# Scheduling of the residual norms beside the last FFN group: which list they join and when that list is emptied

A Trainium2 kernel in Tile, reviewed for correctness before it was run.

## The reference

~~~python
import jax, jax.numpy as jnp
from jax import lax
import numpy as np
D_MODEL = 1024
BATCH = 1
SEQ = 1024
DEPTH = 1
DEC_BATCH = 8
DEC_SEQ = 8
PAST_LEN = 2048
PAGE_SIZE = 128
FOX_HEADS = 8
FOX_HEAD_DIM = 64
GLA_HEADS = 4
GLA_KEY_DIM = 64
GLA_VAL_DIM = 128
GLA_GATE_RANK = 16
GLA_GATE_TAU = 16.0
GLA_CHUNK = 64
Q_BLOCK = 128
FFN_DIM = 2752
NORM_EPS = 1e-6
PROJ_SIZES = (
    FOX_HEADS * FOX_HEAD_DIM,
    FOX_HEADS * FOX_HEAD_DIM,
    FOX_HEADS * FOX_HEAD_DIM,
    FOX_HEADS,
    GLA_HEADS * GLA_KEY_DIM,
    GLA_HEADS * GLA_KEY_DIM,
    GLA_HEADS * GLA_VAL_DIM,
    GLA_HEADS * GLA_VAL_DIM,
    GLA_GATE_RANK,
)
PROJ_WIDTH = sum(PROJ_SIZES)
MIX_WIDTH = FOX_HEADS * FOX_HEAD_DIM + GLA_HEADS * GLA_VAL_DIM
kernel_name = 'fox_gla_parallel_heads_macaron_step'
def rmsnorm(x, g):
    x32 = x.astype(jnp.float32)
    y = x32 * lax.rsqrt(jnp.mean(x32 * x32, axis=-1, keepdims=True) + NORM_EPS)
    return (y * g.astype(jnp.float32)).astype(x.dtype)
def swiglu(x, w_gu, w_down):
    gate, up = jnp.split(x @ w_gu, 2, axis=-1)
    return (jax.nn.silu(gate) * up) @ w_down
def macaron_half(x, g_pre, w_gu, w_down, g_post):
    return x + 0.5 * rmsnorm(swiglu(rmsnorm(x, g_pre), w_gu, w_down), g_post)
def project(u, w_in, b_f, w_a2, b_a):
    B, T, _ = u.shape
    z = u @ w_in
    offs = np.cumsum(PROJ_SIZES)[:-1].tolist()
    fq, fk, fv, ff, gq, gk, gv, gg, ga = jnp.split(z, offs, axis=-1)
    fq = fq.reshape(B, T, FOX_HEADS, FOX_HEAD_DIM)
    fk = fk.reshape(B, T, FOX_HEADS, FOX_HEAD_DIM)
    fv = fv.reshape(B, T, FOX_HEADS, FOX_HEAD_DIM)
    logf = jax.nn.log_sigmoid((ff + b_f).astype(jnp.float32))
    gq = gq.astype(jnp.float32).reshape(B, T, GLA_HEADS, GLA_KEY_DIM) * (GLA_KEY_DIM ** -0.5)
    gk = gk.astype(jnp.float32).reshape(B, T, GLA_HEADS, GLA_KEY_DIM)
    gv = gv.astype(jnp.float32).reshape(B, T, GLA_HEADS, GLA_VAL_DIM)
    gg = gg.reshape(B, T, GLA_HEADS, GLA_VAL_DIM)
    log_a = jax.nn.log_sigmoid((ga @ w_a2 + b_a).astype(jnp.float32)) / GLA_GATE_TAU
    log_a = log_a.reshape(B, T, GLA_HEADS, GLA_KEY_DIM)
    return fq, fk, fv, logf, gq, gk, gv, gg, log_a
def merge(fox_o, gla_o, gla_g, g_gla, w_o):
    B, T = fox_o.shape[:2]
    gla_o = rmsnorm(gla_o, g_gla).astype(fox_o.dtype) * jax.nn.silu(gla_g)
    mix = jnp.concatenate([fox_o.reshape(B, T, -1), gla_o.reshape(B, T, -1)], axis=-1)
    return mix @ w_o
def fox_prompt(q, k, v, logf):
    B, T, H, D = q.shape
    c = jnp.swapaxes(jnp.cumsum(logf, axis=1), 1, 2)
    k_pos = jnp.arange(T)
    scale = D ** -0.5
    def block(i):
        start = i * Q_BLOCK
        qb = lax.dynamic_slice_in_dim(q, start, Q_BLOCK, axis=1)
        cb = lax.dynamic_slice_in_dim(c, start, Q_BLOCK, axis=2)
        s = (jnp.einsum('bqhd,bkhd->bhqk', qb, k).astype(jnp.float32) * scale
             + cb[..., :, None] - c[..., None, :])
        mask = (start + jnp.arange(Q_BLOCK))[:, None] >= k_pos[None, :]
        p = jax.nn.softmax(jnp.where(mask, s, -jnp.inf), axis=-1).astype(v.dtype)
        return jnp.einsum('bhqk,bkhd->bqhd', p, v)
    o = lax.map(block, jnp.arange(T // Q_BLOCK))
    return jnp.moveaxis(o, 0, 1).reshape(B, T, H, D)
def fox_sample(q, k, v, logf, pool_k, pool_v, pool_logf, page_table):
    DB, S, H, D = q.shape
    P = page_table.shape[1] * PAGE_SIZE
    pk = pool_k[page_table].reshape(DB, P, H, D)
    pv = pool_v[page_table].reshape(DB, P, H, D)
    plf = pool_logf[page_table].reshape(DB, P, H).astype(jnp.float32)
    rev = lax.cumsum(plf, axis=1, reverse=True)
    after = jnp.concatenate([rev[:, 1:], jnp.zeros_like(rev[:, :1])], axis=1)
    cn = jnp.swapaxes(jnp.cumsum(logf, axis=1), 1, 2)
    scale = D ** -0.5
    s_past = (jnp.einsum('bqhd,bkhd->bhqk', q, pk).astype(jnp.float32) * scale
              + cn[..., :, None] + jnp.swapaxes(after, 1, 2)[:, :, None, :])
    s_new = (jnp.einsum('bqhd,bkhd->bhqk', q, k).astype(jnp.float32) * scale
             + cn[..., :, None] - cn[..., None, :])
    causal = jnp.tril(jnp.ones((S, S), dtype=bool))
    s_new = jnp.where(causal, s_new, -jnp.inf)
    p = jax.nn.softmax(jnp.concatenate([s_past, s_new], axis=-1), axis=-1).astype(v.dtype)
    return (jnp.einsum('bhqk,bkhd->bqhd', p[..., :P], pv)
            + jnp.einsum('bhqk,bkhd->bqhd', p[..., P:], v))
def gla_chunk(q, k, v, log_a, s0):
    L = q.shape[1]
    b = jnp.cumsum(log_a, axis=1)
    o_inter = jnp.einsum('blhk,bhkv->blhv', q * jnp.exp(b), s0)
    causal = jnp.tril(jnp.ones((L, L), dtype=bool))
    diff = b[:, :, None] - b[:, None, :]
    decay = jnp.exp(jnp.where(causal[None, :, :, None, None], diff, -jnp.inf))
    attn = jnp.einsum('bthk,bshk,btshk->bhts', q, k, decay)
    o_intra = jnp.einsum('bhts,bshv->bthv', attn, v)
    b_last = b[:, -1]
    k_dec = k * jnp.exp(b_last[:, None] - b)
    s_new = jnp.exp(b_last)[..., None] * s0 + jnp.einsum('blhk,blhv->bhkv', k_dec, v)
    return o_inter + o_intra, s_new
def gla_prompt(q, k, v, log_a):
    B, T, H, K = q.shape
    nc = T // GLA_CHUNK
    def to_chunks(a):
        return jnp.moveaxis(a.reshape((B, nc, GLA_CHUNK) + a.shape[2:]), 1, 0)
    def step(s, xs):
        o, s_new = gla_chunk(xs[0], xs[1], xs[2], xs[3], s)
        return s_new, o
    s0 = jnp.zeros((B, H, K, GLA_VAL_DIM), jnp.float32)
    s_fin, o = lax.scan(step, s0, (to_chunks(q), to_chunks(k), to_chunks(v), to_chunks(log_a)))
    return jnp.moveaxis(o, 0, 1).reshape(B, T, H, GLA_VAL_DIM), s_fin
def setup_inputs(seed: int = 0) -> dict:
    key = jax.random.key(seed)
    ks = jax.random.split(key, 32)
    n_pages = PAST_LEN // PAGE_SIZE
    used = DEC_BATCH * n_pages
    n_pool = used + max(1, used // 4)
    def w(k, shape, fan_in):
        return jax.random.normal(k, (DEPTH,) + shape, jnp.float32) * (fan_in ** -0.5)
    def gain(k, n):
        return 1.0 + 0.05 * jax.random.normal(k, (DEPTH, n), jnp.float32)
    x_prompt = jax.random.normal(ks[0], (BATCH, SEQ, D_MODEL), jnp.float32)
    x_sample = jax.random.normal(ks[1], (DEC_BATCH, DEC_SEQ, D_MODEL), jnp.float32)
    cache_k = jax.random.normal(ks[2], (DEPTH, n_pool, PAGE_SIZE, FOX_HEADS, FOX_HEAD_DIM), jnp.float32)
    cache_v = jax.random.normal(ks[3], (DEPTH, n_pool, PAGE_SIZE, FOX_HEADS, FOX_HEAD_DIM), jnp.float32)
    logf_logit = float(np.log(PAST_LEN)) + 2.0 + 0.5 * jax.random.normal(
        ks[4], (DEPTH, n_pool, PAGE_SIZE, FOX_HEADS), jnp.float32)
    cache_logf = jax.nn.log_sigmoid(logf_logit)
    state_gla = 0.5 * jax.random.normal(ks[5], (DEPTH, DEC_BATCH, GLA_HEADS, GLA_KEY_DIM, GLA_VAL_DIM), jnp.float32)
    page_table = jax.random.permutation(ks[6], n_pool)[:used].reshape(DEC_BATCH, n_pages).astype(jnp.int32)
    return {
        'x_prompt': x_prompt,
        'x_sample': x_sample,
        'cache_k': cache_k,
        'cache_v': cache_v,
        'cache_logf': cache_logf,
        'state_gla': state_gla,
        'page_table': page_table,
        'ffn1_norm_pre': gain(ks[7], D_MODEL),
        'ffn1_w_gu': w(ks[8], (D_MODEL, 2 * FFN_DIM), D_MODEL),
        'ffn1_w_down': w(ks[9], (FFN_DIM, D_MODEL), FFN_DIM),
        'ffn1_norm_post': gain(ks[10], D_MODEL),
        'mix_norm_pre': gain(ks[11], D_MODEL),
        'w_in': w(ks[12], (D_MODEL, PROJ_WIDTH), D_MODEL),
        'b_forget': jax.random.uniform(ks[13], (DEPTH, FOX_HEADS), jnp.float32, 1.0, 5.0),
        'w_gate_up': w(ks[14], (GLA_GATE_RANK, GLA_HEADS * GLA_KEY_DIM), GLA_GATE_RANK),
        'b_gate': 0.1 * jax.random.normal(ks[15], (DEPTH, GLA_HEADS * GLA_KEY_DIM), jnp.float32),
        'gla_norm': gain(ks[16], GLA_VAL_DIM),
        'w_out': w(ks[17], (MIX_WIDTH, D_MODEL), MIX_WIDTH),
        'mix_norm_post': gain(ks[18], D_MODEL),
        'ffn2_norm_pre': gain(ks[19], D_MODEL),
        'ffn2_w_gu': w(ks[20], (D_MODEL, 2 * FFN_DIM), D_MODEL),
        'ffn2_w_down': w(ks[21], (FFN_DIM, D_MODEL), FFN_DIM),
        'ffn2_norm_post': gain(ks[22], D_MODEL),
    }
def reference(x_prompt, x_sample, cache_k, cache_v, cache_logf, state_gla, page_table,
              ffn1_norm_pre, ffn1_w_gu, ffn1_w_down, ffn1_norm_post,
              mix_norm_pre, w_in, b_forget, w_gate_up, b_gate, gla_norm, w_out, mix_norm_post,
              ffn2_norm_pre, ffn2_w_gu, ffn2_w_down, ffn2_norm_post):
    hp = x_prompt
    hs = x_sample
    kp_l, vp_l, fp_l, sp_l = [], [], [], []
    ks_l, vs_l, fs_l, ss_l = [], [], [], []
    for l in range(DEPTH):
        hp = macaron_half(hp, ffn1_norm_pre[l], ffn1_w_gu[l], ffn1_w_down[l], ffn1_norm_post[l])
        fq, fk, fv, lf, gq, gk, gv, gg, la = project(rmsnorm(hp, mix_norm_pre[l]), w_in[l],
                                                     b_forget[l], w_gate_up[l], b_gate[l])
        fo = fox_prompt(fq, fk, fv, lf)
        go, s_p = gla_prompt(gq, gk, gv, la)
        hp = hp + rmsnorm(merge(fo, go, gg, gla_norm[l], w_out[l]), mix_norm_post[l])
        hp = macaron_half(hp, ffn2_norm_pre[l], ffn2_w_gu[l], ffn2_w_down[l], ffn2_norm_post[l])
        kp_l.append(fk.astype(cache_k.dtype))
        vp_l.append(fv.astype(cache_v.dtype))
        fp_l.append(lf.astype(cache_logf.dtype))
        sp_l.append(s_p.astype(state_gla.dtype))
        hs = macaron_half(hs, ffn1_norm_pre[l], ffn1_w_gu[l], ffn1_w_down[l], ffn1_norm_post[l])
        fq, fk, fv, lf, gq, gk, gv, gg, la = project(rmsnorm(hs, mix_norm_pre[l]), w_in[l],
                                                     b_forget[l], w_gate_up[l], b_gate[l])
        fo = fox_sample(fq, fk, fv, lf, cache_k[l], cache_v[l], cache_logf[l], page_table)
        go, s_s = gla_chunk(gq, gk, gv, la, state_gla[l].astype(jnp.float32))
        hs = hs + rmsnorm(merge(fo, go, gg, gla_norm[l], w_out[l]), mix_norm_post[l])
        hs = macaron_half(hs, ffn2_norm_pre[l], ffn2_w_gu[l], ffn2_w_down[l], ffn2_norm_post[l])
        ks_l.append(fk.astype(cache_k.dtype))
        vs_l.append(fv.astype(cache_v.dtype))
        fs_l.append(lf.astype(cache_logf.dtype))
        ss_l.append(s_s.astype(state_gla.dtype))
    new_k_prompt = jnp.stack(kp_l, 0)
    new_v_prompt = jnp.stack(vp_l, 0)
    new_logf_prompt = jnp.stack(fp_l, 0)
    new_gla_prompt = jnp.stack(sp_l, 0)
    new_k_sample = jnp.stack(ks_l, 0)
    new_v_sample = jnp.stack(vs_l, 0)
    new_logf_sample = jnp.stack(fs_l, 0)
    new_gla_sample = jnp.stack(ss_l, 0)
    return (hp, hs, new_k_prompt, new_v_prompt, new_logf_prompt, new_gla_prompt,
            new_k_sample, new_v_sample, new_logf_sample, new_gla_sample)
_drawn_inputs = setup_inputs
def setup_inputs(seed=0):
    import zlib
    import numpy as np
    out = dict(_drawn_inputs(seed))
    spreads = {}
    factors = {'cache_logf': 8.0, 'ffn2_norm_post': 3.575}
    for name, (base, spread) in spreads.items():
        noise = np.random.default_rng([zlib.crc32(name.encode()), seed]).standard_normal(out[name].shape)
        drawn = base * np.exp(spread * noise) if base else spread * noise
        out[name] = __import__('jax').numpy.asarray(drawn.astype(out[name].dtype))
    for name, factor in factors.items():
        out[name] = (out[name] * factor).astype(out[name].dtype)
    return out
~~~

## The kernel before

This version deadlocked:

~~~text
DeadlockException: Deadlock detected!
Tile x_3915_25218 (needed by I-25220, InstDMACopy from kernel.py::425) is waiting for a slot of tag 'x' of pool 'R' (bufs=4); all of that tag's slots are held by x_3908_25158, x_3909_25160, x_3910_25162, x_3911_25164.
Tile nrows_3919_25255 (needed by I-25256, InstMatmult from kernel.py::305) is waiting for a slot of tag 'rows' of pool 'ps5' (bufs=1); all of that tag's slots are held by nrows_3897_25102.
Tile mm_3922_25308 (needed by I-25309, InstMatmult from kernel.py::177) is waiting for a slot of tag 'mm' of pool 'pm' (bufs=3); all of that tag's slots are held by mm_3917_25228, mm_3920_25266, mm_3921_25301.
If the tiles on a line above must be live at the same time, raise bufs= for their tag or give some of them another tag.
  line 1853, in kernel: with tile.TileContext(nc) as tc:
~~~

Parts that the change does not touch are left out, as marked.

~~~python
from contextlib import ExitStack
import numpy as np
import concourse.bass as bass
import concourse.tile as tile
from concourse import mybir
from concourse.masks import make_identity
F32 = mybir.dt.float32
F32R = mybir.dt.float32r
I32 = mybir.dt.int32
U8 = mybir.dt.uint8
AF = mybir.ActivationFunctionType
ALU = mybir.AluOpType
AX = mybir.AxisListType
PSUM = bass.MemoryType.PSUM
DRAM = bass.MemoryType.DRAM
P = 128
D = 1024
KB = 8
TP = 1024
TS = 64
T = TP + TS
HALF = 512
H1N = T - HALF
CH = [(0, 256), (256, 256), (512, 256), (768, 320)]
LASTN = 256
NHB = 22
HB_TAIL = 0
GROUPS = [[0, 1], [2, 3, 4, 5], [6, 7, 8, 9], [10, 11, 12, 13], [14, 15, 16, 17], [18, 19], [20, 21]]
GROUPS1 = [[0, 1, 2, 3], [4, 5, 6, 7], [8, 9, 10, 11], [12, 13, 14, 15], [16, 17, 18, 19], [20, 21]]
EPS = 1e-6
NW = 3
NRAWW = 2
NSUMS = 3
NCW = 320
NMM = 3
STEP = 2.0
DREDUCE = 6.0
DROWS = 2.0
COL = 0.42e-3
# ... lines 40 to 46 left out
def together(*gens):
    live = list(gens)
    while live:
        for g in list(live):
            if next(g, live) is live:
# ... lines 52 to 54 left out
class Sums:
# ... lines 56 to 60 left out
    def load(self, s):
        if self.first is self:
# ... lines 63 to 65 left out
            new = lambda tag: self.f.H.tile([P, 2 * h], F32, name=s.uid(tag), tag=tag, bufs=1)
            x, z = new("wx"), self.f.H.tile([P, 2 * h], F32, name=s.uid("wz"), tag="wz", bufs=2)
# ... lines 68 to 79 left out
class Feed:
# ... lines 81 to 85 left out
    def _raw(self):
# ... lines 87 to 91 left out
        t = s.W.tile([P, KB * P], F32, name=s.uid("wr"), tag="wraw", bufs=NRAWW)
# ... lines 93 to 99 left out
    def _split(self):
        s = self.step
        i = len(self.parts)
        while len(self.raws) <= i:
            self._raw()
        t, n = self.raws[i]
        req = self.reqs[i]
        place = None if isinstance(req, Sums) else req[1]
        if place is None:
            hi = s.W.tile([P, KB * P], F32R, name=s.uid("wh"), tag="whi", bufs=NW)
            lo = s.W.tile([P, KB * P], F32R, name=s.uid("wl"), tag="wlo", bufs=NW)
# ... lines 111 to 114 left out
    def pump(self, ahead=None):
        ahead = ahead or self.ahead
        while len(self.parts) < min(len(self.reqs), self.freed + ahead):
            self._split()
        while len(self.raws) < min(len(self.reqs), len(self.parts) + NRAWW):
            self._raw()
        while len(self.raws) < min(len(self.reqs), len(self.parts) + NSUMS) and isinstance(self.reqs[len(self.raws)], Sums):
            self._raw()
    def get(self):
        while len(self.parts) <= self.taken:
            self._split()
        self.taken += 1
# ... lines 127 to 136 left out
class Step:
    def __init__(self, ctx, tc, A, O):
        self.ctx, self.tc, self.nc, self.A, self.O = ctx, tc, tc.nc, A, O
        nc = self.nc
        self.const = ctx.enter_context(tc.tile_pool(name="const", bufs=1))
        self.dram = ctx.enter_context(tc.tile_pool(name="dram", bufs=1, space=DRAM))
        self.n = 0
        self.side, self.quick, self.bg, self.pend = [], [], [], []
        self.ncw, self.ssb, self.xb = NCW, 3, 2
        self.ready = set()
        self.kept, self.later = False, []
        self.last, self.pin = {}, True
        self.calm, self.haste = False, 0.0
        self.held = False
        self.rate = self.due = self.now = 0.0
        self.banks = dict(col=("col", 1), col2=("col", 1), rows=("rows", 1))
        cp = self.const
        self.ident = cp.tile([P, P], F32, name="ident")
        make_identity(nc, self.ident)
        self.ones = cp.tile([P, P], F32, name="ones")
        nc.vector.memset(self.ones, 1.0)
        self.mhalf = cp.tile([P, 4], F32, name="mhalf")
        nc.vector.memset(self.mhalf, -0.5)
        self.gain = cp.tile([P, 6, KB], F32, name="gain")
# ... lines 161 to 186 left out
    def tick(self, us):
        self.flush()
        self.now += us
        self.step_side()
        self.due += us * self.rate
        while self.due >= 1:
            self.due -= 1
            self.piece()
    def step_side(self, force=False):
        for q in list(self.quick) + self.side[:1]:
            if force or self.now >= q[1]:
                with ExitStack() as st:
# ... lines 199 to 201 left out
                if d is self:
                    (self.quick if q in self.quick else self.side).remove(q)
                else:
                    q[1] = self.now + (d or STEP)
    def beside(self, g, quick=False, begin=False):
        d = next(g, self) if begin else 0.0
        if d is not self:
            (self.quick if quick else self.side).append([g, self.now + (d or 0.0)])
    def piece(self):
        if self.bg and next(self.bg[0], self) is self:
            del self.bg[0]
    def in_calm(self):
        while self.kept and not self.calm:
            yield 1.0
    def drain(self, quick=False):
        self.flush()
        while self.quick or (self.side and not quick):
            self.step_side(True)
    def at(self, c0):
        return (*self.ua, c0) if c0 < HALF else (*self.ub, c0 - HALF)
    def mm(self, n):
        return self.pm.tile([P, 512], F32, name=self.uid("mm"), tag="mm", bufs=self.nmm)[:, :n]
# ... lines 224 to 227 left out
    def other(self, n):
        return self.px.tile([P, 512], F32, name=self.uid("mx"), tag="mx", bufs=3)[:, :n]
# ... lines 230 to 244 left out
    def square(self, yk, k, n, pool, sums):
        nc = self.nc
        if k < 2:
            sums.append(pool.tile([P, self.ncw], F32, name=self.uid("ss"), tag=f"ss{k}", bufs=self.ssb))
        sq = sums[k] if k < 2 else pool.tile([P, self.ncw], F32, name=self.uid("sq"), tag="sq", bufs=2)
# ... lines 250 to 256 left out
    def ptile(self, kind):
        tag, bufs = self.banks[kind]
        return self.ps.tile([P, 512], F32, name=self.uid("n" + kind), tag=tag, bufs=bufs)
# ... lines 260 to 266 left out
    def rms_quick(self, y, n, pool):
# ... lines 268 to 271 left out
        for k in range(KB):
            tag, bufs = [("ss0", self.ssb), ("ss1", self.ssb), ("sq", 2)][k // 3]
            t = pool.tile([P, self.ncw], F32, name=self.uid("sq"), tag=tag, bufs=bufs)[:, :n]
# ... lines 275 to 286 left out
    def rms_col(self, col, m, pool):
        nc = self.nc
        v = pool.tile([P, 4], F32, name=self.uid("nv"), tag="nv", bufs=6)
# ... lines 290 to 293 left out
    def stat(self, sums, n, pool, out):
        yield self.haste or DREDUCE
        out.append(self.rms(sums, n, pool, "col"))
    def rms_diag(self, vs, pool):
        m = vs.shape[-1]
        dg = pool.tile([P, (self.ncw + P - 1) // P, P], F32, name=self.uid("dg"), tag="dg", bufs=1)
# ... lines 300 to 306 left out
    def need(self, key):
        while key not in self.ready:
            self.step_side(True)
    def norm(self, y, y0, c0, n, pool, post=None, pre=None, v=None, key=None):
        nc = self.nc
# ... lines 312 to 317 left out
        if post:
            gi, res, out = post
            xs = []
            def fetch():
                k = 2 * len(xs)
                if k < KB:
                    xs.append(pool.tile([P, 2, self.ncw], F32, name=self.uid("x"), tag="x", bufs=self.xb))
                    nc.sync.dma_start(xs[-1][:, :, :n], res[:, k:k + 2, c0:c0 + n])
            for _ in range(self.xb):
                fetch()
        while not v:
            yield
        yield self.haste / 3 or 2.0
        dg = self.rms_diag(v[0], pool)
        yield self.haste / 3 or DROWS
        if post:
            rb = self.rms_rows(dg, n)
            self.held = self.haste > 0
            sums = []
            for k in range(KB):
# ... lines 338 to 367 left out
    def end_begin(self, e):
# ... lines 369 to 374 left out
        e.dg = self.W.tile([P, KB, P], F32, name="gdiag", tag="wraw", bufs=NRAWW)
        nc.gpsimd.tensor_tensor(out=e.dg, in0=self.ident.unsqueeze(1).to_broadcast([P, KB, P]), in1=self.gain[:, e.gi, :].unsqueeze(2).to_broadcast([P, KB, P]), op=ALU.mult)
    def end_norm(self, e):
        nc = self.nc
        parts = [(b, h) for h in range(2) for b in range(e.n // P)]
        tile = lambda tag: [self.W.tile([P, D], F32, name=self.uid(tag), tag=tag, bufs=NW) for _ in range(e.n // P)]
# ... lines 381 to 398 left out
    def later_norm(self, raw, c0, n, pool, post):
        nc = self.nc
        gi, res, out = post
        tile = lambda: pool.tile([P, 2, self.ncw], F32, name=self.uid("x"), tag="x", bufs=self.xb)[:, :, :n]
        while not self.kept:
            yield 5.0
        self.pin = True
# ... lines 406 to 433 left out
    def ffn(self, w_gu, w_dn, f):
# ... lines 435 to 437 left out
        def make(g):
            hid.clear()
            for hb in g:
                hid[hb] = [f.H.tile([P, f.n], F32R, name=self.uid(t), tag=t, bufs=4) for t in ("hh", "hl")]
# ... lines 442 to 451 left out
        def sg(hb):
            sgs[hb] = f.H.tile([P, f.n], F32, name=self.uid("sg"), tag="sg", bufs=2)
# ... lines 454 to 467 left out
        def tail(w, c0, n):
# ... lines 469 to 472 left out
            def evac():
                x = None
                if f.tanh:
                    x = f.H.tile([P, NCW], F32, name=self.uid("gx"), tag="gx", bufs=1)[64:, :n]
# ... lines 477 to 489 left out
            for hbs in ((g[:-1], last) if len(g) > 1 else (g,)):
                for part in parts:
                    d2, w, wt, c0, n, s0, sums = part
                    hi, lo = w
                    o = slice(c0 - f.b0, c0 - f.b0 + n)
                    seq = []
                    for e in range(2):
                        for hb in hbs:
                            i = g.index(hb)
                            hh, hl = hid[hb]
                            s = slice(s0 + (2 * i + e) * P, s0 + (2 * i + e) * P + P)
                            x, xl = hh[:, o], hl[:, o]
                            if hb == HB_TAIL:
                                ops = [(wt[:, e * P:e * P + P], x), (hi[:, s], xl)]
                            else:
                                ops = [(hi[:, s], x), (hi[:, s], xl), (lo[:, s], x)]
                            seq.append(((d2, c0, e), i, ops))
                    for key, i, ops in seq:
                        if key not in pds:
                            pds[key] = self.bank(len(pds), n)
                        for j, (a, x) in enumerate(ops):
                            self.matmul(pds[key], a, x, start=(i == 0 and j == 0), stop=(i == len(g) - 1 and j == len(ops) - 1))
                        self.tick(len(ops) * n * COL)
                    if hbs is last:
                        self.soon(lambda part=part: evac_down(pds, first, *part))
        def evac_down(pds, first, d2, w, wt, c0, n, s0, sums):
            if first and f.room:
                self.need(("sevens", f.b0))
            for e in range(2):
                k = 2 * d2 + e
                yk = f.y[:, k, c0 - f.y0:c0 - f.y0 + n]
                if first:
                    self.note(nc.scalar.copy(yk, pds[d2, c0, e]))
                else:
                    self.note(nc.vector.tensor_tensor(out=yk, in0=yk, in1=pds[d2, c0, e], op=ALU.add))
                if sums is not None and not f.raw:
                    self.square(yk, k, n, f.N, sums)
            if sums is not None and d2 == 3:
                if f.raw:
                    f.after(c0, n)
                    return
                if f.end and c0 == f.end.c0:
                    f.end.sums = sums
                    return
                v = []
                self.beside(self.stat(sums, n, f.N, v), True)
                self.beside(f.after(c0, n, v), self.haste > 0)
        def job_first(g, ws):
            make(g)
            for hb in g:
                sg(hb)
            for i, (c0, n) in enumerate(f.firsts):
                f.first(i)
                if f.room and len(g) == 2 and i == len(f.firsts) - 1 and not f.early:
                    self.beside(sevens(), True)
                tail(ws[0], c0, n)
                if i == len(f.firsts) - 1:
                    self.feed.free(1, NW)
                gate(g[1], ws[1], c0, n)
                up(g[1], ws[2], c0, n)
        def job_gate(g, hb, w, chunks):
            if hb == g[0]:
                make(g)
            if f.room and hb == 2 and HB_TAIL in g:
                self.beside(sevens(), True)
            sg(hb)
            for c in chunks:
                gate(hb, w, *c)
        def job_up(hb, w, chunks):
            for c in chunks:
                up(hb, w, *c)
        def seven(z, w, half, b, done):
            hi, lo = w
            xh, xl = f.operands[b]
            n = f.n // 2
            z.turn = (z.turn + 1) % 2
            ps = self.mm(n) if z.turn or self.nmm > 3 else self.other(n)
            for k in range(KB // 2):
                s = slice((half * KB // 2 + k) * P, (half * KB // 2 + k + 1) * P)
                ops = [(hi[:, s], xh[:, k]), (hi[:, s], xl[:, k]), (lo[:, s], xh[:, k])]
                for j, (a, x) in enumerate(ops):
                    nc.tensor.matmul(ps, a, x, start=(k == 0 and j == 0), stop=(k == KB // 2 - 1 and j == len(ops) - 1))
                self.tick(len(ops) * n * COL)
            def evac():
                late = self.later[:1]
                del self.later[:1]
                done(ps)
                for fn in late:
                    fn()
            self.soon(evac)
        def job_seven(g, hb, i, z, w):
            n = f.n // 2
            a, b = slice(0, n), slice(n, 2 * n)
            add = lambda out, x, y: self.keep(nc.vector.tensor_tensor(out=out, in0=x, in1=y, op=ALU.add))
            if i == 0:
# ... lines 585 to 587 left out
                z.up = f.H.tile([P, 2 * n], F32, name=self.uid("up"), tag="up", bufs=1)
# ... lines 589 to 620 left out
                def third(ps):
                    add(t[:, b], z.u, ps)
                    if last:
                        for fn in (silu, mul, high, low):
                            fn(b)
                    else:
                        self.later += [lambda fn=fn: fn(whole) for fn in (silu, mul, high, low)]
                seven(z, w, 0, "b22", third)
            self.flush()
        def sevens():
            n = f.n // 2
            y = f.y
            b11, b12, b21, b22 = [y[:, r, c] for r in (slice(0, 4), slice(4, 8)) for c in (slice(0, n), slice(n, 2 * n))]
            uh, ul, _ = self.at(f.b0)
            f.operands = dict(b11=(uh[:, :4, :n], ul[:, :4, :n]), b21=(uh[:, 4:, :n], ul[:, 4:, :n]), b22=(uh[:, 4:, n:], ul[:, 4:, n:]))
            f.operands.update(f.room())
            for nm, out, p, q in (("t1", b11, b12, b11), ("t3", b12, b22, b12), ("t2", b22, b22, b11), ("t4", b21, b21, b22)):
                for h in (slice(0, 2), slice(2, 4)):
                    with self.tc.issue_after(self.mark):
                        nc.vector.tensor_tensor(out=out[:, h], in0=p[:, h], in1=q[:, h], op=ALU.subtract)
                    yield 1.0
                    hi, lo = f.operands[nm]
                    with self.tc.issue_after(self.mark):
                        self.split(hi[:, h], lo[:, h], out[:, h])
                    yield 1.0
            self.ready.add(("sevens", f.b0))
        f.sevens = sevens
        def job_down(g, d2, w, chunks, final):
            wt = None
            if HB_TAIL in g:
                wt = f.H.tile([P, 2 * P], F32R, name=self.uid("wt"), tag="wt", bufs=2)
                nc.scalar.copy(wt[:64, :], w[0][:64, :2 * P].bitcast(F32))
                nc.vector.tensor_copy(wt[64:, :], w[1][64:, :2 * P].bitcast(F32))
            for c in chunks:
                s = None
                if final:
                    s = sums.setdefault(c, [])
                down(g, d2, w, wt, *c, HB_TAIL in g, 0, s)
        def job_last(g, ws, cs):
            self.kept, self.pin, self.haste = False, False, 3.0
            make(g)
            for hb in g:
                sg(hb)
            for c in cs:
                if f.end and c[0] == f.end.c0:
                    self.end_begin(f.end)
                for i, hb in enumerate(g):
                    gate(hb, ws[2 * i], *c)
                    up(hb, ws[2 * i + 1], *c)
                s = []
                for d2 in range(4):
                    down(g, d2, ws[4 + d2 // 2], None, *c, False, d2 % 2 * 4 * P, s)
        jobs = []
        for g, chunks, kind in f.plan:
            if kind == "jobs":
                jobs += chunks
                continue
            if kind == "first":
                jobs.append(([gu(0), gu(1), gu(2)], lambda *ws, g=g: job_first(g, ws), 1))
                for hb in g[2:]:
                    jobs.append(([gu(2 * hb - 1)], lambda w, g=g, hb=hb, c=chunks: job_gate(g, hb, w, c), 0))
                    jobs.append(([gu(2 * hb)], lambda w, hb=hb, c=chunks: job_up(hb, w, c), 0))
            elif kind == "last":
                up4 = [gu(2 * hb - 1 + i) for hb in g for i in range(2)]
                dn = [[w_dn[d2][:, 2 * P * g[0]:2 * P * (g[-1] + 1)] for d2 in d] for d in ((0, 1), (2, 3))]
                reqs = up4[:3] + [(r, f.place(i)) for i, r in enumerate([up4[3]] + dn)]
                jobs.append((reqs, lambda *ws, g=g, c=chunks: job_last(g, ws, c), 0))
                continue
            elif kind == "sevens":
                for hb in g:
                    z, first = Part(), None
                    for i in range(4):
                        it = Sums(w_gu[2 * hb - 1], w_gu[2 * hb], f, first)
                        first = first or it
                        jobs.append(([it], lambda w, g=g, hb=hb, i=i, z=z: job_seven(g, hb, i, z, w), 0))
            else:
                for hb in g:
                    jobs.append(([gu(2 * hb - 1)], lambda w, g=g, hb=hb, c=chunks: job_gate(g, hb, w, c), 0))
                    jobs.append(([gu(2 * hb)], lambda w, hb=hb, c=chunks: job_up(hb, w, c), 0))
            if g[0] in f.between:
                jobs.append(([], f.between[g[0]], 0))
            fin = kind == "final"
            cs = [c for c in CH if chunks[0][0] <= c[0] < sum(chunks[-1])] if fin and not f.raw else chunks
            ds = []
            if kind == "sevens":
                ds = list(range(3 - len(cs)))
                jobs.append(([[w_dn[d2][:, 2 * P * g[0]:2 * P * (g[-1] + 1)]] for d2 in ds],
                             lambda *ws, g=g, ds=ds, cs=cs: downs(g, [(d2, w, None, *c, 0, None) for d2, w in zip(ds, ws) for c in cs], False), 0))
            for d2 in range(len(ds), 4):
                jobs.append(([[w_dn[d2][:, 2 * P * g[0]:2 * P * (g[-1] + 1)]]], lambda w, g=g, d2=d2, cs=cs, fin=fin: job_down(g, d2, w, cs, fin), 0))
        return jobs
    def work(self, jobs):
        self.feed = Feed(self, [r if isinstance(r, (tuple, Sums)) else (r, None) for rs, *_ in jobs for r in rs])
# ... lines 714 to 719 left out
NU = 25
U_FQ, U_FK, U_GATE, U_FV, U_GG, U_GQ, U_GK, U_GV = 0, 4, 8, 9, 13, 17, 19, 21
ORDER0 = [0, 4, 1, 8, 5, 2, 6, 3, 7, 9, 10, 11, 12, 17, 18, 19, 20, 21, 22, 23, 24, 13, 14, 15, 16]
ORDER1 = [8, 0, 4, 1, 5, 2, 6, 3, 7, 17, 18, 19, 20, 9, 10, 11, 12, 21, 22, 23, 24, 13, 14, 15, 16]
NHEAD = 3
NRAW = 10
NAF = 3
AHEAD = 8
LEAD = 3
NB = 8
DGATE = 8.0
DLOGF = 15.0
NPG = 16
# ... lines 733 to 737 left out
class StepA(Step):
    def setup_a(self):
        cp, nc = self.const, self.nc
        dr = self.dram
        self.qs = dr.tile([2, 4, P, T], F32, name="qs")
        self.ks = dr.tile([2, 4, P, T], F32, name="ks")
        self.vs = dr.tile([4, P, KB, P], F32, name="vs")
        self.vss = dr.tile([4, TS, P], F32, name="vss")
        self.augs = dr.tile([8, 2, TP], F32, name="augs")
        self.cns = dr.tile([2, 8, TS], F32, name="cns")
        self.afs = dr.tile([2, 8, NB * NPG, P], F32, name="afs")
        self.gqs = dr.tile([2, P, T], F32, name="gqs")
        self.gks = dr.tile([2, P, T], F32, name="gks")
        self.gbs = dr.tile([2, P, T], F32, name="gbs")
        self.ggs = dr.tile([4, P, T], F32, name="ggs")
        self.gvs = dr.tile([9, P, 512], F32, name="gvs")
        self.zero = cp.tile([P, 1], F32, name="zero")
        nc.vector.memset(self.zero, 0.0)
        self.gS = cp.tile([P, 2, P], F32, name="gS")
        self.cend = cp.tile([8, 4], F32, name="cend")
    def load_a(self):
        nc, A = self.nc, self.A
        for nm, shape in (("wa2", [P, 256]), ("ba", [P, 2]), ("rst", [P, 256 + TS])):
            t = self.UB.tile(shape, F32, name=nm)
# ... lines 762 to 765 left out
        self.bf = self.UB.tile([40, 1], F32, name="bf")
        nc.sync.dma_start(self.bf[32:40, :], A["bf"])
    def unit(self, u, w, c0, n):
        pt = self.gemm(w, c0, n, u == U_GATE)
        self.soon(lambda: self.beside(self.proj_evac(u, c0, n, pt), True, True))
    def proj_evac(self, u, c0, n, pt):
        nc, O, st = self.nc, self.O, self.st
# ... lines 773 to 830 left out
    def gates(self, c0, n, pt):
# ... lines 832 to 835 left out
        aux = lambda nm: self.ps.tile([P, 512], F32, name=self.uid(nm), tag="aux", bufs=self.naux)
# ... lines 837 to 864 left out
        N = 8 * nb
# ... lines 866 to 902 left out
    def past_bias(self, pool, room):
        nc, A = self.nc, self.A
        big = lambda t: t[:, :KB * P].rearrange("p (h t) -> p h t", t=P)
        idx = pool.tile([P, 1], I32, name="idx", bufs=1)
        nc.sync.dma_start(idx, A["pt_col"])
        later = pool.tile([P, P], F32, name="later", bufs=1)
# ... lines 909 to 914 left out
        tot = pool.tile([P, 8], F32, name="tot", bufs=1)
# ... lines 916 to 934 left out
    def fetch_page(self, n, kind, p, t):
        nc, A = self.nc, self.A
        self.raws[n] = raw = self.XR.tile([P, 2, 512], F32, name=self.uid("pr"), tag="raw", bufs=NRAW)
# ... lines 938 to 947 left out
    def first_pages(self, XR):
        nc, A = self.nc, self.A
        self.XR, self.raws, self.page_dmas = XR, {}, []
        self.pgt = XR.tile([1, P], I32, name="pgt", bufs=1)
        nc.sync.dma_start(self.pgt, A["pt_row"])
        self.rows, iota = [XR.tile([P, P], I32, name=nm, bufs=1) for nm in ("rows", "iota")]
# ... lines 954 to 960 left out
    def sample(self, X, ps):
        nc, A = self.nc, self.A
        NK = NPG * P
        cst = lambda nm, shape, dt=F32: X.tile(shape, dt, name=nm, bufs=1)
        tmp = lambda nm, shape, dt: X.tile(shape, dt, name=nm, tag="ob", bufs=2)
        self.mixs = cst("mixs", [P, 4, TS])
        q2 = X.tile([P, 2, 4, TS], F32, name="q2", tag="two", bufs=2)
# ... lines 968 to 1003 left out
        def key_step(n, p, t):
            raw = page_step(n)
            j, hf, s = t // 4, t % 4 // 2, t % 2
            if t == 0:
                S[p] = X.tile([P, NK + TS], F32, name=self.uid("S"), tag="S", bufs=2)
                mx[p] = X.tile([P, 8], F32, name=self.uid("mx"), tag="mx", bufs=2)
            if t % 4 == 0:
                box["sp"] = ps.tile([P, 512], F32, name=self.uid("sp"), tag="S", bufs=2)
# ... lines 1012 to 1017 left out
        def new_keys(p):
            sp = ps.tile([P, 512], F32, name=self.uid("sp"), tag="S", bufs=2)
# ... lines 1020 to 1029 left out
        def turn(p, j):
            if j == 0:
                box["pT"] = X.tile([P, NPG, P], F32, name=self.uid("pT"), tag="pT", bufs=1)
            pT, s = box["pT"], S[p]
            tp = ps.tile([P, 512], F32, name=self.uid("tp"), tag="pt", bufs=1)
# ... lines 1035 to 1041 left out
        def value_step(n, p, t):
            raw = page_step(n)
            if t == 0:
                box["po"] = ps.tile([P, 512], F32, name=self.uid("po"), tag="o", bufs=1)
# ... lines 1046 to 1049 left out
            if t == NPG - 1:
# ... lines 1051 to 1053 left out
                box["ob"] = X.tile([P, 2 * P], F32, name=self.uid("ob"), tag="ob", bufs=2)
                nc.scalar.activation(out=box["ob"], in_=po, func=AF.Copy, scale=mx[p][:, 7:8])
        def out(p):
            ob = box["ob"]
            ot = ps.tile([P, 512], F32, name=self.uid("ot"), tag="pt", bufs=1)
# ... lines 1059 to 1065 left out
        NP = NB // 2
# ... lines 1067 to 1110 left out
        k2 = X.tile([P, 2, 4, TS], F32, name="k2", tag="two", bufs=2)
# ... lines 1112 to 1136 left out
QC = [(0, 256), (256, 256), (512, 256), (768, 256)]
LEV = [64, 32, 16, 8, 4, 2, 1]
RATE0 = 1.2
RATES = 0.42
# ... lines 1141 to 1143 left out
INSERT = 6
XB = 4
GLOAD = 1
GSTEP = 4
GPOOL = 1
GDVE = 4
class StepB(StepA):
    def setup_b(self, B, w):
        nc, A = self.nc, self.A
        cst = lambda nm, shape, dt=F32: B.tile(shape, dt, name=self.uid(nm), tag=nm, bufs=1)
# ... lines 1154 to 1158 left out
        lm = B.tile([P, 7, P], I32, name=self.uid("lm"), tag="E", bufs=1)
# ... lines 1160 to 1162 left out
        cm = B.tile([P, P], F32, name=self.uid("cm"), tag="kd", bufs=1)
# ... lines 1164 to 1185 left out
    def aux(self, nm, *shape):
        return self.ps.tile(list(shape) or [P, 512], F32, name=self.uid(nm), tag="aux", bufs=self.naux)
    def fox_load(self, c, h, B, w):
# ... lines 1189 to 1192 left out
        ka = B.tile([P, w], F32R, name=self.uid("ka"), tag="ka", bufs=2)
        kb = self.kb[h % 2]
        qa = B.tile([P, 256], F32R, name=self.uid("qa"), tag="qa", bufs=2)
# ... lines 1196 to 1203 left out
        if h % 2 == 0:
            self.v = B.tile([P, w // P, P], F32, name=self.uid("v"), tag="v", bufs=2)
            nc.sync.dma_start(self.v[:, :nk // P, :], self.vs[h // 2, :, :nk // P, :])
        return ka, kb, qa, qb, self.v
    def fox_scores(self, c, i, ld, B, w):
# ... lines 1209 to 1213 left out
        sp = self.ps.tile([P, w], F32, name=self.uid("s2"), tag="S", bufs=1024 // w)
        p = B.tile([P, w], F32, name=self.uid("p"), tag="p", bufs=self.fp)
# ... lines 1216 to 1222 left out
        mx = B.tile([P, 4], F32, name=self.uid("fm"), tag="fm", bufs=4)
# ... lines 1224 to 1228 left out
    def fox_turn(self, c, i, k0, p, pT):
# ... lines 1230 to 1232 left out
        tp = self.ps.tile([P, 512], F32, name=self.uid("tp"), tag="tp", bufs=1)
# ... lines 1234 to 1237 left out
    def fox_out(self, c, h, v, pT, B, put):
# ... lines 1239 to 1252 left out
        t = B.tile([P, 256], F32, name=self.uid("pl"), tag="pl", bufs=1)
        nc.scalar.copy(t[r], po[x, :256])
        nc.vector.tensor_tensor(out=put(r, h // 2, q0), in0=po[r, :256], in1=t[r], op=ALU.add)
    def fox(self, cs, B, put, w, done=None):
# ... lines 1257 to 1274 left out
        yield
        while issue():
            yield
        for k, (c, h) in enumerate(heads):
            pT = B.tile([P, w // P, 256], F32, name=self.uid("pT"), tag="pT", bufs=2)
            for i in range(2):
# ... lines 1281 to 1283 left out
                turned.add((k, i))
                while issue():
                    yield
            self.fox_out(c, h, loads[k][4], pT, B, put)
# ... lines 1288 to 1290 left out
    def gla_prep(self, ti, B):
# ... lines 1292 to 1297 left out
        v = B.tile([P, 512], F32, name=self.uid("gv"), tag="gv", bufs=2)
        nc.sync.dma_start(v[:n, :], self.gvs[ti, :n, :])
        lev = [4, 2, 1] if smp else LEV
        L = len(lev)
        nbt = NB if smp else 1
        w = n // nbt
        E = B.tile([P, 7, 2, P], F32, name=self.uid("E"), tag="E", bufs=1)
        gt = lambda nm, shape=(P, 2, P), bufs=1: B.tile(list(shape), F32, name=self.uid(nm), tag=nm, bufs=bufs)
# ... lines 1306 to 1338 left out
    def gla_mid(self, ti, B):
# ... lines 1340 to 1343 left out
        L = len(lev)
        b, q, k, v, E, kd, eb = self.tile_in[ti]
        gt = lambda nm, shape=(P, 2, P), bufs=1: B.tile(list(shape), F32, name=self.uid(nm), tag=nm, bufs=bufs)
# ... lines 1347 to 1379 left out
    def gla_post(self, ti, put, B):
# ... lines 1381 to 1386 left out
        gt = lambda nm, shape=(P, 2, P), bufs=1: B.tile(list(shape), F32, name=self.uid(nm), tag=nm, bufs=bufs)
# ... lines 1388 to 1447 left out
    def _gl(self, B, nm, src, a, t0, n):
        t = B.tile([P, a, P], F32, name=self.uid(nm), tag=nm, bufs=1 if a == 4 else 2)
# ... lines 1450 to 1458 left out
    def states(self, B):
        S0t = B.tile([P, KB, 2 * P], F32, name="S0", bufs=1)
# ... lines 1461 to 1473 left out
    def wout_jobs(self, chunks, f):
        def job(j, c0, n, parts, w):
            ps = self.gemm(w, c0, n)
            def evac():
# ... lines 1478 to 1481 left out
                if j == KB - 1:
                    for p0, m, s in parts:
                        v = []
                        self.beside(self.stat(s, m, f.N, v), True)
                        self.beside(f.after(p0, m, v))
            self.soon(evac)
        jobs = []
# ... lines 1489 to 1493 left out
    def finish_bg(self):
        while self.bg:
            self.piece()
    def pool(self, name, keep=False, **kw):
        st = self.ctx if keep else ExitStack()
        return st.enter_context(self.tc.tile_pool(name=name, bufs=1, reuse_waits="tile", **kw)), st.close
    def second(self, p4):
        nc = self.nc
        self.ps, closep = self.pool("psX", space=PSUM)
        X, close = self.pool("X", side="right")
        self.rate = RATES
        yield from self.sample(X, self.ps)
# ... lines 1506 to 1509 left out
        self.ps, closep = self.pool("psB1", space=PSUM)
        B, close = self.pool("B1", side="right")
        self.rate = RATE1
        self.naux, self.fp = 2, 2
# ... lines 1514 to 1517 left out
        def put(r, a, q0):
            if r.start == 0:
                mo[a] = B.tile([P, 256], F32, name=self.uid("mo"), tag="mo", bufs=2)
# ... lines 1521 to 1532 left out
        R, _ = self.pool("R", keep=True, side="right")
        self.ub = [R.tile([P, KB, H1N], F32R, name=f"ub2{i}") for i in range(2)]
        p4.y = R.tile([P, KB, H1N], F32, name="y1")
# ... lines 1536 to 1546 left out
    def whole(self):
        tc, nc, A, O = self.tc, self.nc, self.A, self.O
        self.setup_a()
        self.y0d = self.dram.tile([P, KB, HALF], F32, name="y0d")
        self.h1 = self.dram.tile([P, KB, T], F32, name="h1")
        self.h2 = self.dram.tile([P, KB, T], F32, name="h2")
        self.mixd = self.dram.tile([P, KB, H1N], F32, name="mixd")
# ... lines 1554 to 1556 left out
        UA, _ = self.pool("UA", keep=True)
        self.ua = [UA.tile([P, KB, HALF], F32R, name=f"ua{i}") for i in range(2)]
        flata = [u.rearrange("p k n -> p (k n)") for u in self.ua]
        UB, close_ub = self.pool("UB", side="right")
        self.UB = UB
        self.ub = [UB.tile([P, KB, H1N], F32R, name=f"ub{i}") for i in range(2)]
# ... lines 1563 to 1566 left out
        y0 = F.tile([P, KB, HALF], F32, name="y0")
        y1 = F.tile([P, KB, H1N], F32, name="y1")
# ... lines 1569 to 1573 left out
        G = GROUPS
        MID = [(0, 512), (512, 256), (768, 320)]
        def sums(f, room, old, first=lambda: None):
            m, n = KB // 2 * f.n // 2, f.n // 2
            def rooms():
                cut = lambda r, i: [t[:, i * m:i * m + m].rearrange("p (k n) -> p k n", k=KB // 2) for t in r]
                more = [f.H.tile([P, m], F32R, name=f"t4{i}", tag=f"t4{i}", bufs=1) for i in range(2)] if f.n > HALF else room
# ... lines 1581 to 1587 left out
        def first1(i):
# ... lines 1589 to 1594 left out
            if i == 0:
                self.beside(self.norm(y0, 0, *CH[1], F, pre=0, key="f1"))
                self.beside(rows1())
        v1 = {c: [] for c in CH[2:]}
        def rows1():
            while not self.kept:
                yield 5.0
            yield 20.0
# ... lines 1603 to 1616 left out
        def next1():
            self.kept = self.pin = False
            for c in CH[2:]:
                self.beside(self.norm(y1, HALF, *c, F, pre=0, key="f1", v=v1[c]))
        def ahead1():
            self.flush()
            for c in CH[2:]:
                self.need(("f1", c[0]))
            self.beside(f1b.sevens(), True)
        def away(c0, n):
            for k in range(0, KB, 4):
                nc.sync.dma_start(self.y0d[:, k:k + 4, c0:c0 + n], y0[:, k:k + 4, c0:c0 + n])
        def next2():
            self.kept = False
            for c0, n in CH[:2]:
                nc.sync.dma_start(y0[:, :, c0:c0 + n], self.y0d[:, :, c0:c0 + n])
                self.beside(self.norm(y0, 0, c0, n, F, (1, A["xT"], self.h1), 2, None, "p"))
        def plan1(chunks, then, m, G=G):
            return ([(G[0], chunks, "first")] + [(g, chunks, "sevens") for g in G[1:m]] + ([(None, [([], then, 0)], "jobs")] if then else [])
                    + [(g, chunks, "mid") for g in G[m:-1]] + [(G[-1], chunks, "final")])
        f1a = Part(b0=0, n=HALF, y=y0, y0=0, H=F, N=F, tanh=False, firsts=CH[:2], first=first1, plan=plan1(MID[:1], None, 5, GROUPS1), raw=True, after=away,
                   between={GROUPS1[4][0]: next1, GROUPS1[5][0]: ahead1})
        f1b = Part(b0=HALF, n=H1N, y=y1, y0=HALF, H=F, N=F, tanh=False, firsts=CH[2:], first=lambda i: self.need(("f1", CH[3][0])), early=True,
                   plan=plan1(MID[1:], next2, 5),
                   after=lambda c0, n, v: self.norm(y1, HALF, c0, n, F, (1, A["xT"], self.h1), 2, v, "p"))
        sums(f1a, flatb, None)
        own = []
        def old1():
            h = KB * P // 2
            if not own:
                own.extend([F.tile([P, KB // 2 * H1N // 2], F32, name=f"o4{i}", tag=f"t4{i}", bufs=1) for i in range(2)])
                f1a.temps = [F.tile([P, HALF // 2], F32, name=f"q{i}", bufs=1) for i in range(3)]
# ... lines 1649 to 1655 left out
        def st2(dt):
            self.turn = not self.turn
            t = "hh" if self.turn else "hl"
            return F.tile([P, H1N], dt, name=self.uid("st"), tag=t, bufs=4)
        def hook2(j):
# ... lines 1661 to 1663 left out
            if j == 3:
                self.beside(self.past_bias(F, y0), True, True)
        j2 = self.proj_jobs(ORDER0, lambda j: [(0, 512)], hook2)
        p3 = Part(whole=False)
        def start3():
# ... lines 1669 to 1679 left out
            Y, _ = self.pool("Y0", keep=True)
            p3.y = Y.tile([P, KB, HALF], F32, name="y0")
            B, p3.close = self.pool("B0")
            p3.B = B
            self.st = lambda dt: B.tile([P, 512], dt, name=self.uid("st"), tag="st", bufs=5)
# ... lines 1685 to 1689 left out
            def linear():
                while not p3.whole:
                    yield
                yield from self.gla((0, 1, 2, 3), B, gput)
# ... lines 1694 to 1706 left out
        j3 = self.proj_jobs(ORDER1, lambda j: CH[2:], hook3)
        w0 = Part(y0=0, after=lambda c0, n, v: self.norm(p3.y, 0, c0, n, w0.N, (3, self.h1, self.h2), 4, v, "f2"))
        p4 = Part()
        def mid3():
# ... lines 1711 to 1716 left out
            self.st = lambda dt: N.tile([P, 384], dt, name=self.uid("st"), tag="st", bufs=5)
            w0.y, w0.N = p3.y, N
            self.beside(self.first_pages(XR), True, True)
        jobs += j3[:UNITS1] + [([], mid3, 0)] + self.wout_jobs([CH[:2]], w0) + j3[UNITS1:]
        f2 = Part(b0=0, n=HALF, y0=0, tanh=True, firsts=CH[:2],
# ... lines 1722 to 1730 left out
        def mid4():
            self.finish_bg()
            f2.N = w1.N = f3.N = p4.R
            w1.y = f3.y = p4.y
        w1 = Part(y0=HALF, after=lambda c0, n, v: self.norm(p4.y, HALF, c0, n, p4.R, (3, self.h1, self.h2), 4, v, "f2"))
        def after2(c0, n):
            nc.sync.dma_start(self.y0d, p3.y)
            for c in CH[:2]:
                self.beside(self.later_norm(self.y0d, *c, p4.R, (5, self.h2, O["yT"])))
            self.ready.add("spilt")
        f2.raw = True
        f2.after = after2
        H0 = MID[:1]
        f2.plan = [(G[0], H0, "first")] + [(g, H0, "mid") for g in G[1:INSERT]]
# ... lines 1745 to 1748 left out
        f3 = Part(b0=HALF, n=H1N, y0=HALF, tanh=False, firsts=CH[2:],
                  plan=[(G[0], MID[1:], "first")] + [(g, MID[1:], "sevens") for g in G[1:6]] + [(G[6], [(HALF, T - LASTN - HALF), (T - LASTN, LASTN)], "last")],
                  place=lambda i: lambda: [u[:, 2 * i:2 * i + 2].rearrange("p a n -> p (a n)") for u in self.ua],
                  after=lambda c0, n, v: self.norm(p4.y, HALF, c0, n, p4.R, (5, self.h2, O["yT"]), None, v),
                  end=Part(c0=T - LASTN, n=LASTN, y0=HALF, gi=5, res=self.h2, out=O["yL"]))
        sums(f3, flata, lambda: p3.y, lambda: self.need("spilt"))
# ... lines 1755 to 1775 left out
def ffn_w(wgu, wd):
    F = wd.shape[0]
# ... lines 1778 to 1787 left out
NU=25
# ... lines 1789 to 1823 left out
OUTS={'yT':((128,8,832),f),'yL':((256,1024),f),'kT':((4,128,1088),f),'vT':((4,128,1088),f),'logf':((9,128,8),f),'gp':((128,2,128),f),'gs':((8,128,2,128),f)}
# ... lines 1825 to 1845 left out
def kernel(**inputs):
# ... lines 1847 to 1850 left out
    A = {n: nc.dram_tensor("in_" + n, a.shape, mybir.dt.from_np(a.dtype), kind="ExternalInput").ap() for n, a in arrays.items()}
    O = {n: nc.dram_tensor("out_" + n, s, mybir.dt.from_np(np.dtype(d)), kind="ExternalOutput").ap() for n, (s, d) in OUTS.items()}
# ... lines 1853 to 1858 left out
~~~

## The change

The closing group of the second FFN half finishes the chunk at column 512 while the deferred norm of the first half may still be running. Both use the `x` slots of pool `R` and the single `rows` bank, so the change makes them run one after the other. The chunk's norm joins the ordinary `side` list instead of `quick`. `job_last` also empties `side` before the gate and up matmuls of the final 256 columns, so that the deferred norm is out of the way.

~~~diff
--- before.py
+++ after.py
@@ -532,9 +532,9 @@
                     f.end.sums = sums
                     return
                 v = []
                 self.beside(self.stat(sums, n, f.N, v), True)
-                self.beside(f.after(c0, n, v), self.haste > 0)
+                self.beside(f.after(c0, n, v))
         def job_first(g, ws):
             make(g)
             for hb in g:
                 sg(hb)
@@ -663,8 +663,10 @@
                 sg(hb)
             for c in cs:
                 if f.end and c[0] == f.end.c0:
                     self.end_begin(f.end)
+                    while self.side:
+                        self.step_side(True)
                 for i, hb in enumerate(g):
                     gate(hb, ws[2 * i], *c)
                     up(hb, ws[2 * i + 1], *c)
                 s = []
~~~

## The check

The check is the build for the chip, then a run in the instruction-level simulator with its race detector on. The run must end, and the outputs must be finite and agree with the reference within bounds. The ways it can end:

A. it passes
B. a data race: two accesses to the same memory (SBUF, PSUM or DRAM) that nothing orders, a PSUM bank conflict among them
C. a semaphore race: a wait that different increments can meet, or an increment or clear that is not ordered with a wait and can change what the wait sees
D. deadlock or hang: instructions wait on each other for ever, whether the build finds the cycle, the simulator stops, or the run times out
E. NaN or inf turns up in an output or on the way
F. wrong values: finite, but they differ from the reference by more than the check allows
G. a read of memory that was never written or still holds another tile's data, or an access out of bounds
H. the build refuses the kernel: no space, an operand or instruction that the hardware rules do not allow, or a check of the builder such as low-precision accumulation
I. the chip stops the program with an error

## The review, before the run

**The old cycle.** Line 425, which asks for `x_3915`, lies in `later_norm`. `x_3908` to `x_3911` are four consecutive `x` tiles, which matches `for _ in range(self.xb): fetch()` in `norm` for columns 512 to 831. That norm then needs `nrows_3919`, whose only bank is held by `nrows_3897`, allocated earlier by the running `later_norm`. `later_norm` cannot release the bank without `x_3915`, and all four slots belong to the norm. The cause is two generators interleaved because one of them was in `quick`.

**What the first hunk does.** `step_side` advances `list(self.quick) + self.side[:1]`. A generator appended with `begin=False` runs no code until it is at the head of `side`. The norm therefore issues its four fetches only after `later_norm` has ended and all accessors of its `x` and `rows` tiles have been emitted. The norm takes 4 tiles of 2 blocks, and `fetch` then sees `k = 8`, so it asks for no fifth. Four slots and one `rows` bank are enough for one generator at a time.

**The norm's own wait.** `while not v: yield` needs `stat`, which stays in `quick`. It is stepped in the same passes as the head of `side`, forced or not, so `v` fills.

**What the second hunk sees.** The last `down` of chunk (512, 320) queues `evac_down` with `soon` after its last `tick`. The tile numbers suggest that it is flushed at the first tick of the next `gate`. At the new loop `side` then holds the unfinished `later_norm`, and the norm joins an empty list afterwards. If `end_begin` flushes, the norm is drained behind `later_norm`, which is also a legal order. `later_norm` reads `y0d` and `h2` and needs nothing from the pending evacuation of `p4.y`.

**Can the loop spin for ever?** This is the place that deserves the least trust. `later_norm` opens with `while not self.kept: yield 5.0`, and `job_last` has just set `self.kept` to False. An unstarted `later_norm` would never leave `side`. Two are queued by `after2`, one for each of `CH[:2]`. The generator in the deadlock report already had its `rows` tile, so it was past that wait.

If it had been the first of the two, the second would have spun at any later forced drain. The old trace nevertheless reached the exit of `TileContext`. Unless an omitted line sets `kept` again before the closing drain, both had passed the wait, and the one in progress was the second. The sevens phase gives them time: 18 blocks of 7 products, each 12 × 288 × 0.42e-3 = 1.45 us, is about 183 us before the downs are counted. `in_calm` also falls through when `kept` is False.

**Other slots.** `end_begin` takes a `wraw` slot exactly as before, and all weights of the group were obtained before `job_last` was called. The pending evacuation holds down-projection banks during the drain, but `later_norm` uses `col` and `rows`, not `mm`. The `mm` line in the report looks like a consequence of the blocked norm, since nothing in the `mm` order changes.

**End of the program.** `drain(quick=True)` does not wait for `side` to empty. If an omitted line calls it before `end_norm`, the norm may now finish after `end_norm` begins. It would already hold its own `x` and `rows` tiles, so this costs time rather than forming an obvious cycle.

**Races and semaphores.** No manual semaphore is touched. Every reordered access is to a pool tile or a DRAM tensor tracked from program order. `later_norm` and the norm write different columns of `yT` (0 to 511, then 512 to 831).

**Shapes, numerics, initialisation.** No operand, shape, dtype or start flag changes. The sums for 512 to 831 are complete before `stat` is queued, because `evac_down` queues it only at `d2 == 3`. Emission order does not alter any sum.

**Residual risk.** A second slot cycle that the first one hid, or the `kept` wait, would both show as D. Hidden lines around `held` and `pin` could add issue edges.

Chances: A 0.73, B 0.03, C 0.01, D 0.15, E 0.01, F 0.03, G 0.01, H 0.02, I 0.01.

Forecast: A.

## The result

The version passed the check. It also gave the right result on a Trainium2 chip.

## Why

**What the earlier run fixes.** The version before deadlocked when Tile scheduled it, and this one passed. Two things differ: which list the norm joins, and the loop that empties `side` before the last chunk.

By tile number the emission order was `nrows_3897`, then `x_3908` to `x_3911`, then `x_3915`, then `nrows_3919`. The load at line 425 lies in `later_norm`, whose `def` is line 399. So `later_norm` was asking for `x_3915` after four other `x` tiles had already been placed. Four consecutive tiles match `for _ in range(self.xb): fetch()` in `norm`, with the report's four slots.

The holders come first in each case. `x_3915` waits for `x_3908` to `x_3911`. These wait for the norm's rows, `nrows_3919`, which waits for `nrows_3897`. That closes if `nrows_3897` belongs to the running `later_norm`, whose remaining reads need `x_3915`. The ownership is inferred, because lines 406 to 433 are left out.

**Why `x` and `rows` no longer cross.** In the code shown, `haste` becomes 3.0 only in `job_last`, so the old argument `self.haste > 0` sent only this chunk's norm to `quick`. `step_side` steps every entry of `quick` that is due or forced, but of `side` only `self.side[:1]`. On `side`, and with `begin` False, the norm runs no line until `later_norm` has been removed. Every `x` and `rows` tile of `later_norm` then precedes the norm's in tag order, and none of its work waits on the norm.

The norm takes four `x` tiles. After them `k` is 8, `if k < KB` is false, and it asks for no fifth. A small slip could bring the crossing back: returning the norm to `quick` while a deferred norm is part-way through, as the version before appears to have done.

**Why the norm still gets its input.** `while not v: yield` needs `stat`, which stays in `quick` and is stepped in the same passes as the head of `side`. Had `stat` gone to the tail of `side` behind a waiting norm, `v` would never fill (not run).

**The new loop.** `while self.side: self.step_side(True)` ends only if each generator ends. `later_norm` begins with `while not self.kept: yield 5.0`, and `job_last` has set `self.kept` to False. An unstarted `later_norm` in `side` would spin there unless something stepped in the loop set `kept`. The build finished, so this did not happen. Queuing `after2`'s norms later could bring it about (not run).

In the visible code the chunk's last `evac_down` is queued by `self.soon` after its last `tick`. Unless `soon`, `end_begin` or another left-out line flushes before then, the norm joins `side` after the loop. If one of them does, the norm is drained behind `later_norm`. Both orders are serial.

**Values.** No operand, shape or start flag changed. `stat` is queued only at `d2 == 3`, after the squares of all eight blocks. `later_norm` covers columns 0 to 511 and the norm 512 to 831, so their order changes no sum.

**Not settled.** No run has one hunk without the other. The first alone already serialises the two norms. The second alone would do so only if the norm had not joined `quick` before the loop. The second may also keep `side` clear for the closing norm, which no run tests. Why `mm_3917`, `mm_3920` and `mm_3921` stayed held is not shown either; no `mm` request changed and the line vanished, which fits a consequence of the blocked norms.

## On a chip

This version also gave the right result on a Trainium2 chip, so nothing is left open for that run. In general, the Trainium skill's "PSUM — Partial Sum Buffer" says that two engines in one bank and quadrant at once raise an error and are not held back, and that `has_written` bits persist from earlier kernels; a simulator pass alone does not settle real timing or that starting state. The hardware statements rest on that page; no run here shows a difference between simulator and chip.

## The review in hindsight

The review was right. The deciding step was "A generator appended with `begin=False` runs no code until it is at the head of `side`", read together with `list(self.quick) + self.side[:1]`. It turned two interleaved users of `x` and `rows` into one after the other, and the review then counted the norm's four tiles against four slots.

It also named a place where the new code could hang, the `kept` wait inside the forced loop. It argued against that from the earlier report: the old trace had reached the exit of `TileContext`, and the `later_norm` in progress was already past the wait. That argument carried a stated condition about left-out lines, and the passing build agrees with it.

One point stayed open and did no harm. The review read the visible order in the down-projection loop, `self.tick(...)` before `self.soon(...)`, and took from the tile numbers that the flush comes at the first tick of the next `gate`. It did not depend on that, since it found the order with an earlier flush legal too.

## What to carry to other kernels

When two generators share small pools and each holds one tag while it asks for another, check which scheduling list each one sits in. Running one to its end before the other's first tile removes that crossing without more slots, but each generator must still be counted against the slots by itself. For any loop that forces a list empty, read each generator's waits and find who sets their flags, since code just above the loop may have cleared one. Check too that the producer a drained generator waits for is stepped in the same loop.
